# A change to a kernel

A Trainium2 kernel in Tile. Each change is traced through the code before it is run; then its result is given, and at the end why.

## The inputs

From the reference program:

~~~python
D_MODEL = 2048
BATCH = 1
SEQ = 256
DEPTH = 2
N_MIXERS = 2
N_ATTN_LAYERS = (DEPTH + N_MIXERS - 1) // N_MIXERS
N_RNN_LAYERS = DEPTH // N_MIXERS
GRID_W = 64
ROPE_THETA = 10000.0
HEAD_DIM = 128
N_Q_HEADS = D_MODEL // HEAD_DIM
N_KV_HEADS = 4
GQA_GROUP = N_Q_HEADS // N_KV_HEADS
Q_BLOCK = 128
ROPE_AXIS_DIM = HEAD_DIM // 2
ROPE_FREQS = ROPE_AXIS_DIM // 2
QKV_DIM = (N_Q_HEADS + 2 * N_KV_HEADS) * HEAD_DIM
D_RNN = D_MODEL
RNN_BLOCK_W = 256
RNN_BLOCKS = D_RNN // RNN_BLOCK_W
CONV_W = 4
CONV_LEFT = 2
CONV_RIGHT = CONV_W - 1 - CONV_LEFT
LRU_C = 8.0
D_FF = -(-8 * D_MODEL // (3 * 256)) * 256
EPS = 1e-6
kernel_name = "hybrid_axial_gqa_rglru_encoder"
_drawn_inputs = setup_inputs
def setup_inputs(seed: int = 0) -> dict:
    key = jax.random.key(seed)
    ks = jax.random.split(key, 24)
    f32 = jnp.float32
    def nrm(k, shape, fan_in):
        return jax.random.normal(k, shape, f32) * (fan_in ** -0.5)
    def small(k, shape, scale=0.01):
        return jax.random.normal(k, shape, f32) * scale
    u = jax.random.uniform(ks[15], (N_RNN_LAYERS, 2, D_RNN), f32, minval=0.9, maxval=0.999)
    s_lam = u ** (1.0 / LRU_C)
    rnn_lambda = jnp.log(s_lam) - jnp.log1p(-s_lam)
    return {
        "x": jax.random.normal(ks[0], (BATCH, SEQ, D_MODEL), f32),
        "norm_mix": 1.0 + small(ks[1], (DEPTH, D_MODEL), 0.02),
        "norm_ffn": 1.0 + small(ks[2], (DEPTH, D_MODEL), 0.02),
        "attn_w_qkv": nrm(ks[3], (N_ATTN_LAYERS, D_MODEL, QKV_DIM), D_MODEL),
        "attn_q_gain": 1.0 + small(ks[4], (N_ATTN_LAYERS, HEAD_DIM), 0.02),
        "attn_k_gain": 1.0 + small(ks[5], (N_ATTN_LAYERS, HEAD_DIM), 0.02),
        "attn_w_o": nrm(ks[6], (N_ATTN_LAYERS, N_Q_HEADS * HEAD_DIM, D_MODEL), N_Q_HEADS * HEAD_DIM),
        "rnn_w_in": nrm(ks[7], (N_RNN_LAYERS, D_MODEL, 2 * D_RNN), D_MODEL),
        "rnn_conv_w": nrm(ks[8], (N_RNN_LAYERS, CONV_W, D_RNN), CONV_W),
        "rnn_conv_b": small(ks[9], (N_RNN_LAYERS, D_RNN)),
        "rnn_w_a": nrm(ks[10], (N_RNN_LAYERS, 2, RNN_BLOCKS, RNN_BLOCK_W, RNN_BLOCK_W), RNN_BLOCK_W),
        "rnn_b_a": small(ks[11], (N_RNN_LAYERS, 2, D_RNN)),
        "rnn_w_i": nrm(ks[12], (N_RNN_LAYERS, 2, RNN_BLOCKS, RNN_BLOCK_W, RNN_BLOCK_W), RNN_BLOCK_W),
        "rnn_b_i": small(ks[13], (N_RNN_LAYERS, 2, D_RNN)),
        "rnn_lambda": rnn_lambda,
        "rnn_w_out": nrm(ks[14], (N_RNN_LAYERS, D_RNN, D_MODEL), D_RNN),
        "ffn_w_gate": nrm(ks[16], (DEPTH, D_MODEL, D_FF), D_MODEL),
        "ffn_w_up": nrm(ks[17], (DEPTH, D_MODEL, D_FF), D_MODEL),
        "ffn_w_down": nrm(ks[18], (DEPTH, D_FF, D_MODEL), D_FF),
    }
def setup_inputs(seed=0):
    import zlib
    import numpy as np
    out = dict(_drawn_inputs(seed))
    spreads = {}
    factors = {'norm_mix': 3.765,
     'norm_ffn': 2.669,
     'attn_q_gain': 8.0,
     'attn_k_gain': 8.0,
     'rnn_b_a': 44.938,
     'rnn_b_i': 32.626,
     'rnn_conv_b': 3.228}
    for name, (base, spread) in spreads.items():
        noise = np.random.default_rng([zlib.crc32(name.encode()), seed]).standard_normal(out[name].shape)
        drawn = base * np.exp(spread * noise) if base else spread * noise
        out[name] = __import__('jax').numpy.asarray(drawn.astype(out[name].dtype))
    for name, factor in factors.items():
        out[name] = (out[name] * factor).astype(out[name].dtype)
    return out
~~~

## The kernel

This version passes the check below. Parts that the changes do not touch are left out, as marked.

~~~python
from contextlib import ExitStack
from functools import partial
import numpy as np
import concourse.bacc as bacc
import concourse.bass as bass
import concourse.tile as tile
from concourse import mybir
from concourse._compat import with_exitstack
from concourse.bass_utils import run_bass_kernel_spmd
F32 = mybir.dt.float32
F32R = mybir.dt.float32r
AF = mybir.ActivationFunctionType
ALU = mybir.AluOpType
AX = mybir.AxisListType
P = 128
S = 256
D = 2048
KT = D // P
NQ = 16
NKV = 4
GROUP = NQ // NKV
NBLK = 8
# ... lines 23 to 28 stand in the diff
NCOL = D // WIDE
FOUR = WIDE // P
COMMON = {"nsq", "nr", "nrt", "rsq_s", "nj", "ndg", "nrb"}
LOW = {"cb", "xc", "gl"}
EPS = 1e-6
# ... lines 34 to 47 stand in the diff
WHEN_LAST = (5, 9, 13, 17, 19, 20, 21, 24, 24, 25, 26, 27, 33, 39, 39)
# ... lines 49 to 64 stand in the diff
    act, dve, pool, pe, sync = nc.scalar, nc.vector, nc.gpsimd, nc.tensor, nc.sync
    cst = ctx.enter_context(tc.tile_pool(name="cst", bufs=1))
    wp = ctx.enter_context(tc.tile_pool(name="wp", bufs=3))
    xp = ctx.enter_context(tc.tile_pool(name="xp", bufs=16))
    tp = ctx.enter_context(tc.tile_pool(name="tp", bufs=2))
    scope = [tp]
    ps_a = ctx.enter_context(tc.tile_pool(name="ps_a", bufs=4, space=bass.MemoryType.PSUM))
    ps_m = ctx.enter_context(tc.tile_pool(name="ps_m", bufs=4, space=bass.MemoryType.PSUM))
    ffn_scope = ctx.enter_context(ExitStack())
    uid = [0]
    def nm(s):
        uid[0] += 1
        return f"{s}_{uid[0]}"
    def tmp(tag, shape=(P, S), dt=F32, bufs=2):
        pl = tp if tag in COMMON else scope[-2] if tag in LOW else scope[-1]
        return pl.tile(list(shape), dt, tag=tag, name=nm(tag), bufs=bufs)
    newest = {}
    def follow(i, j):
        tc.add_manual_dep(
            i.ins, j.ins.name,
            mybir.DependencyInfo(mybir.DependencyClass.NoSync, mybir.DependencyReason.DATA),
            reason="order",
        )
        return i
    line = {}
    def in_line(eng, i):
        if eng in line:
# ... lines 92 to 95 left out
    def load_half(src, n, pieces=1, then=None, before=None):
        raw = wp.tile([P, HALF, P], F32, tag="raw", name=nm("raw"), bufs=5)
        hi = wp.tile([P, HALF, P], F32R, tag="hi", name=nm("hi"), bufs=5)
        lo = wp.tile([P, HALF, P], F32R, tag="lo", name=nm("lo"), bufs=5)
        newest["load"] = sync.dma_start(out=raw[:, :n, :], in_=src[:, :n, :])
        newest["raw"] = raw
        if then:
            then()
        if before:
            before(raw)
        for i in range(pieces):
            sl = slice(i * n // pieces, (i + 1) * n // pieces)
            newest["tiles"] = hi, lo
            newest["cast"] = in_line("act", act.copy(hi[:, sl, :], raw[:, sl, :]))
            in_line("dve", dve.tensor_tensor(lo[:, sl, :], raw[:, sl, :], hi[:, sl, :].bitcast(F32), ALU.subtract))
        return [(hi[:, i, :], lo[:, i, :]) for i in range(n)]
    def halves(src, kt):
        return [(src[:, a : min(a + HALF, kt), :], min(HALF, kt - a)) for a in range(0, kt, HALF)]
    def wide(name):
        src = w[name]
        return [(src[c, i], HALF) for c in range(src.shape[0]) for i in range(src.shape[1])]
    def pair_plan(steps, together):
        return [(n, (0, 1)) for n in steps[:together]] + [(n, (j,)) for j in range(2) for n in steps[together:]]
    def unit_seven(i):
        return THREE[1:] if i == 0 else THREE
    def unit_plan(i):
        steps = range(KT // 2) if i else FIRST_STEPS
# ... lines 123 to 130 left out
    def ffn_order(l, base):
        units = [wide(f"w_gate{l}"), wide(f"w_up{l}")]
        seq, i = [], 0
        def add(k, cols, forms):
            if k in forms:
                seven_at.append(base + len(seq))
            seq.extend(src[j + k] for src, j in cols)
        for p, n in enumerate(PARTS):
            for _ in range(n // FOUR):
                unit = i // (KT // 2)
                for k, cols in unit_plan(unit):
                    add(k, [(units[j], i) for j in cols], unit_seven(unit))
                i += KT // 2
            down = wide(f"w_down{l}_{p}")
            for c in range(0, len(down), n):
                alone = l == 0 and p == len(PARTS) - 1 and c > 0
                for k, cols in down_plan(n // 2, alone):
# ... lines 148 to 186 stand in the diff
    waiting = []
    def later(delay, fn):
        waiting.append((clock[0] + delay, fn))
    def step():
        clock[0] += 1
        due = [i for i, (t, _) in enumerate(waiting) if t <= clock[0]]
        if due:
            waiting.pop(due[0])[1]()
    def flush():
        while waiting:
# ... lines 197 to 232 stand in the diff
    def square(t):
        return t.rearrange("p c f -> p (c f)")
    coming, ahead = [], []
    def fetch_next():
        if not coming:
            return
        src = order[coming.pop(0) + 1][0]
        t = fp[1].tile([P, HALF, P], F32, tag="sr", name=nm("sr"), bufs=2)
        pool.dma_start(out=t, in_=src)
        pool.dma_start(out=square(t[:, :FOUR, :]), in_=square(src[:, FOUR:, :]), accum_op=ALU.add)
        ahead.append(t)
    def seven_forms():
# ... lines 245 to 249 left out
        xh, xl = (fp[1].tile([P, 3, WIDE], F32R, tag=n, name=nm(n), bufs=1) for n in ("wxh", "wxl"))
# ... lines 251 to 254 left out
        hi, lo = (wp.tile([P, HALF, P], F32R, tag=n, name=nm(n), bufs=5) for n in ("hi", "lo"))
# ... lines 256 to 266 left out
    def x_forms(h0, h1, tag):
        y = fp[0].tile([P, 8, P], F32, tag="tb", name=nm("tb"))
        for i, h in enumerate((h0, h1)):
            o, hi, lo = y[:, 2 * i : 2 * i + 2, :].rearrange("p a t -> p (a t)"), h[:, :S].bitcast(F32), h[:, S:].bitcast(F32)
            dve.tensor_tensor(o, hi, lo, ALU.add)
        for o, a, b in ((4, 1, 3), (5, 0, 4), (6, 0, 1), (7, 2, 5)):
            dve.tensor_tensor(y[:, o, :], y[:, a, :], y[:, b, :], ALU.subtract)
        t = fp[1].tile([P, 2, 4, P], F32R, tag=tag, name=nm(tag), bufs=1)
        act.copy(t[:, 0], y[:, 4:, :])
        dve.tensor_tensor(t[:, 1], y[:, 4:, :], t[:, 0].bitcast(F32), ALU.subtract)
        return [(t[:, 0, i, :], t[:, 1, i, :]) for i in range(4)]
    owed = []
    def settle(n=1):
# ... lines 280 to 286 stand in the diff
            while len(banks[j]) <= a:
                banks[j].append(new_acc())
            return banks[j][a]
        def product(acc, x, wt, last=False):
            for i, (a, b) in enumerate(((x[0], wt[0]), (x[0], wt[1]), (x[1], wt[0]))):
                pe.matmul(acc, a, b, start=id(acc) not in begun, stop=last and i == 2)
                begun.add(id(acc))
            step()
            step()
        def tokens(k, a):
            return [xs[k][:, o + a * P : o + (a + 1) * P] for o in (0, S)]
        seven = [n for n, cols in plan if n in forms]
        for i, (n, cols) in enumerate(plan):
            if n in forms:
# ... lines 301 to 303 left out
                if n == seven[0]:
                    p1, q6, q5, q7 = (ps_m.tile([P, WIDE], F32, tag="pm", name=nm("pm")) for _ in range(4))
# ... lines 306 to 310 left out
                product(q5, s1, t1, last)
                product(q6, s2, t2, last)
                product(bank(0, 1), tokens(2 * n + 1, 1), t4)
                if last:
                    middle(p1, q5, q6, q7)
# ... lines 316 to 321 stand in the diff
                if i:
                    settle()
                hi, lo = (flat(t) for t in newest["tiles"])
                for a in range(2):
                    for k in range(2):
                        product(bank(j, a), tokens(2 * n + k, a), (hi[:, k, :], lo[:, k, :]), end and k == 1)
                if end:
                    done(j, banks[j])
    def merge(p1, q5, q6, q7):
        g, u = (fp[1].tile([P, 2, WIDE], F32, tag=t, name=nm(t), bufs=1) for t in ("fg", "fu"))
        act.copy(g[:, 0, :], p1)
        dve.tensor_tensor(g[:, 1, :], q6, g[:, 0, :], ALU.subtract)
# ... lines 334 to 337 left out
    def three(o, hi, lo, x, start, stop):
        pe.matmul(o, hi, x[:, :S], start=start, stop=False)
        pe.matmul(o, hi, x[:, S:], start=False, stop=False)
        pe.matmul(o, lo, x[:, :S], start=False, stop=stop)
    def sums(acc, wt, xs, k0):
        for k, (hi, lo) in enumerate(wt, k0):
            three(acc, hi, lo, xs[k], k == 0, k == len(xs) - 1)
            step()
    def project_sum(xs):
        bank = new_acc()
        for k0 in range(0, len(xs), HALF):
            sums(bank[:, :S], half(), xs, k0)
        return bank[:, :S], bank[:, S:]
    def project_two(xs, late):
        banks = [new_acc() for _ in range(2)]
        for t in banks:
            sums(t[:, :S], half(), xs, 0)
        rest = [half() for _ in range(2)]
        n = len(xs) - HALF - late
        for t, wt in zip(banks, rest):
            sums(t[:, :S], wt[:n], xs, HALF)
# ... lines 359 to 371 stand in the diff
        return i
    x_tok = cst.tile([P, 2, NCOL, WIDE], F32, tag="x", name="x_tok")
    ident = cst.tile([P, P], F32, tag="ident", name="ident")
    pk = cst.tile([P, PKW], F32, tag="pk", name="pk")
    at = ctx.enter_context(ExitStack())
    ap = at.enter_context(tc.tile_pool(name="ap", bufs=2))
    scope.append(ap)
    xq = [ap.tile([P, 4, S], F32, tag=f"kv{k}", name=f"x{k}", bufs=1) for k in range(KT // 4)]
# ... lines 380 to 391 stand in the diff
    class Norm:
        def __init__(self, gname, gofs, seven=False):
            self.g = (gname, gofs)
            self.seven, self.forms = seven, {}
            self.xs = []
            self.sums = tmp("nsq", (P, 2, NCOL))
        def operand(self, x, wide=False):
            g = col(self.g[0], self.g[1] + len(self.xs))
            t = xp.tile([P, 2 * S], F32R, tag="xg", name=nm("xg"), bufs=16)
            hi, lo = (t[:, o : o + S] for o in (0, S))
            if wide:
                hi, lo = (v.rearrange("p (q t) -> p q t", t=32) for v in (hi, lo))
            i = act.activation(hi, x, AF.Copy, scale=g)
            dve.scalar_tensor_tensor(lo, x, g, hi.bitcast(F32), ALU.mult, ALU.subtract)
            self.xs.append(t)
            return i
        def add(self, c):
            for a in range(2):
                act.activation(tmp("nj", (P, WIDE), mybir.dt.bfloat16, 1), x_tok[:, a, c, :], AF.Square, accum_out=self.sums[:, a, c : c + 1])
            behind = self.finish() if c == NCOL - 1 else None
            for f in turned(x_tok[:, :, c, :], True, behind):
                self.operand(f, True)
            for n in THREE[1:] if self.seven else ():
                if FOUR * c <= 2 * n < FOUR * c + FOUR:
                    self.forms[n] = x_forms(self.xs[2 * n], self.xs[2 * n + 1], f"nf{n}")
        def finish(self):
            ms = tmp("nrt", (P, 2))
# ... lines 419 to 423 left out
        def spread(self):
            dg = tmp("ndg", bufs=1)
            for a in range(2):
                i = dve.tensor_scalar(dg[:, a * P : (a + 1) * P], ident, self.rt[:, a : a + 1], None, ALU.mult)
            def stage():
                pst = ps_m.tile([P, 2 * S], F32, tag="pm", name=nm("pm"))
                for a in range(2):
                    sl = slice(a * P, a * P + P)
                    pe.matmul(pst[:, sl], ones, dg[:, sl], start=True, stop=True)
                self.r = tmp("nrb", bufs=1)
                act.copy(self.r, pst[:, :S])
            later(NORM, stage)
            return i
    def turned(src, both=True, behind=None):
# ... lines 438 to 441 left out
        for q in range(4):
            for i in range(4):
                o, y = f[32 * i : 32 * i + 32, q::4, :, :], b[32 * q : 32 * q + 32, :, i, :]
                y = y.rearrange("p a (k t) -> p a k t", k=FOUR)
                turn = dve.tensor_copy if i % 2 and both else act.copy
# ... lines 447 to 449 left out
        return [f[:, :, k, :] for k in range(FOUR)]
    fp = []
    def open_ffn():
        fp[:] = [ffn_scope.enter_context(tc.tile_pool(name=nm(s), bufs=1)) for s in ("fq", "fp")]
    def rsqrt(v, tag):
        shape = v.shape
        r = tmp(tag, shape)
        t = tmp("rsq_t" if shape[1] == S else "rsq_s", shape)
        table_act(t, v, AF.Ln)
        table_act(r, t, AF.Exp, scale=-0.5)
        dve.tensor_tensor(t, v, r, ALU.mult)
# ... lines 461 to 479 stand in the diff
                g, u = merge(*banks)
                for j, t in enumerate((g, u)):
                    for a in range(2):
                        y = x_tok[:, a, c + j, :]
                        dve.tensor_tensor(y, y, t[:, a, :], ALU.add)
            def done(j, accs):
                for a in range(2):
                    m = 2 if end and c + j == NCOL - 1 else 1
                    for i in range(m):
                        sl = slice(i * WIDE // m, (i + 1) * WIDE // m)
                        y = x_tok[:, a, c + j, sl]
                        dve.tensor_tensor(y, y, accs[a][:, sl], ALU.add)
                        if end:
                            sync.dma_start(out=out[:, a, c + j, sl], in_=y)
                if norm is not None:
                    norm.add(c + j)
# ... lines 496 to 502 left out
    def table_act(*a, **k):
        table_op(act.activation(*a, **k))
# ... lines 505 to 507 left out
    n0 = Norm("norm_mix", 0)
    def load_x(k0, n):
        a = k0 % 4
        sync.dma_start(out=xq[k0 // 4][:, a : a + n, :], in_=w["x"][:, k0 : k0 + n, :])
    def scale_x(i):
        for k in range(2 * i, 2 * i + 2):
# ... lines 514 to 525 stand in the diff
            newest["cast"] = follow(act.activation(o, t, AF.Square, accum_out=msq[:, a, i : i + 1]), newest["cast"])
# ... lines 527 to 675 stand in the diff
        lam = pk[:, PK["lam"] : PK["lam"] + 32]
        e, s, s2, q = (tmp(f"lr{i}", (P, 32), bufs=1) for i in range(4))
        dve.tensor_scalar(s, lam, -1.0, None, ALU.mult)
        dve.tensor_tensor(e, lam, s, ALU.max)
        table_act(e, e, AF.Exp, scale=-1.0)
        dve.tensor_scalar(s2, e, 2.0, None, ALU.add)
        dve.reciprocal(s2, s2)
        dve.tensor_tensor(e, e, s2, ALU.mult)
        dve.tensor_tensor(s2, e, e, ALU.mult)
        dve.tensor_scalar(q, s2, 2.0 / 15.0, 2.0 / 13.0, ALU.mult, ALU.add)
        for d in (11, 9, 7, 5, 3, 1):
            dve.tensor_tensor(q, q, s2, ALU.mult)
            dve.tensor_scalar(q, q, 2.0 / d, None, ALU.add)
        dve.tensor_tensor(q, q, e, ALU.mult)
        dve.scalar_tensor_tensor(q, s, 0.0, q, ALU.max, ALU.add)
# ... lines 691 to 702 stand in the diff
            fetch_next()
        def unit(hid, hid_units, forms, parts, i):
            got = []
            def done(j, accs):
                g, u = got
                for a, acc in enumerate(accs):
                    if j == 0:
                        dve.tensor_tensor(g[:, a, :], acc, g[:, a, :], ALU.add)
                        table_act(g[:, a, :], g[:, a, :], AF.Silu, scale=norm.rt[:, a : a + 1])
                    else:
                        dve.tensor_tensor(u[:, a, :], acc, u[:, a, :], ALU.add)
                        dve.scalar_tensor_tensor(u[:, a, :], u[:, a, :], norm.rt[:, a : a + 1], g[:, a, :], ALU.mult, ALU.mult)
# ... lines 715 to 730 left out
            def split_tiles():
                f = kept["f"][:].rearrange("p q (k t) -> p k q t", k=FOUR)
                h = act_tiles()
                hi, lo = (h[:, :, o : o + S].rearrange("p k (q t) -> p k q t", t=32) for o in (0, S))
# ... lines 735 to 742 left out
        for p, n in enumerate(PARTS):
            hid, units, forms = [], [], {}
# ... lines 745 to 755 left out
    scope.extend([rt.enter_context(tc.tile_pool(name=s, bufs=2)) for s in ("rq", "rp")])
    def conv_branch(ct, accs):
        acc, run = accs
# ... lines 759 to 766 left out
            dve.scalar_tensor_tensor(o, b[:, k : k + S], col("conv_w", KT * k + ct), run, ALU.mult, ALU.add)
        xs = tmp("xs", (P, 2 * S), F32R, bufs=4)
# ... lines 769 to 771 left out
        acc, y = project_sum(nr.xs)
# ... lines 773 to 781 left out
        lo = tmp("glo", (P, 4, P), F32R, bufs=GATE_BUFS)
        hi = tmp("ghi", (P, 4, P), F32R, bufs=GATE_BUFS)
# ... lines 784 to 788 left out
    class Block:
# ... lines 790 to 797 left out
        def gates(self, g):
            b = self.b
            hi, lo = gate_w.pop(4 * b + g)
            pst = ps_m.tile([P, 2 * S], F32, tag="pm", name=nm("pm"))
# ... lines 802 to 808 left out
            for j in range(2):
                bias = col("b_a" if g < 2 else "b_i", (g % 2) * KT + 2 * b + j)
# ... lines 811 to 840 left out
    g_t = sixteen()
    units = [(d, j) for j in range(2) for d in range(2)]
    blk = nxt = None
    for b in range(-1, NBLK):
        blk, nxt = nxt, Block(b + 1) if b + 1 < NBLK else None
        if blk:
            work = [partial(blk.gates, g) for g in range(4)]
            work += [partial(blk.decay, *u) for u in units]
            work += [partial(blk.scan, *u) for u in units]
            work += [blk.gelu] + [partial(blk.finish, j) for j in range(2)]
            when = WHEN_FIRST if not blk.b else WHEN if nxt else WHEN_LAST
            for t, fn in zip(when, work):
                later(t, fn)
        if nxt:
            accs = (project_sum(nr.xs) for _ in range(2)) if blk else project_two(nr.xs, FOUR)
            nxt.xcs = [conv_branch(2 * b + 2 + i, t) for i, t in enumerate(accs)]
            if not blk:
                for g in range(GATE_BUFS):
                    load_gates(g)
# ... lines 860 to 871 stand in the diff
    return np.ascontiguousarray(a.reshape(k // P, P, n // P, P).transpose(2, 1, 0, 3))
def _mixed(a):
# ... lines 874 to 881 stand in the diff
def _consts():
    f = np.float32
    nf = P // 4
    freqs = f(10000.0) ** (-np.arange(nf, dtype=f) / f(nf))
    p = np.array(AXES)
    t = np.arange(S)
    axis, half, fr = p // 64, (p % 64) // 32, freqs[p % 32]
# ... lines 889 to 902 stand in the diff
        1,
    )
# ... lines 905 to 919 stand in the diff
    }
    gates = np.concatenate([inp["rnn_w_a"][0], inp["rnn_w_i"][0]], 0)
    gates = gates.reshape(4, NBLK, 2, P, 2, P).transpose(1, 3, 0, 2, 4, 5)
    arr["w_gates"] = np.ascontiguousarray(gates).reshape(NBLK, P, 16, P)
    for l in range(2):
        arr[f"w_gate{l}"] = _wide(inp["ffn_w_gate"][l])
        arr[f"w_up{l}"] = _wide(inp["ffn_w_up"][l])
        r0 = 0
        for p, n in enumerate(PARTS):
            part = inp["ffn_w_down"][l][r0 * P : (r0 + n) * P]
            arr[f"w_down{l}_{p}"] = _wide(part)
# ... lines 931 to 940 left out
~~~

## The check

Each version is built for the chip and then run in the instruction-level simulator with its race detector on. The run must end, and the outputs must be finite and agree with the reference within bounds. A version can fail by a data race, a semaphore race, a deadlock, NaN or inf, wrong values, a read of memory that it has not written, or a refusal by the build. The simulator fills memory that was never written with NaN and refuses most reads of bytes that still belong to an earlier tile. Tile gives a tile its slot at its first write; tiles of one tag take their slots in the order in which the code first writes them, while other ready work may be reordered; a deadlock over slots is found when the kernel is built. The race detector takes semaphore waits and drains, with what follows from them, as order. Queue order serves between TensorE's matmuls and transposes, except in the row-tile case below; on another engine it does not order a compute instruction's write after an earlier compute instruction's read, whatever the distance. It also counts as data races, when nothing orders them, two engines on one PSUM bank and 32-partition quadrant, reads included; two matmuls from different row tiles of one tiling mode into one bank and quadrant; and two Pool instructions in which different Q7 cores both read or both write the same 16 partitions, the cores being counted from each operand's start partition. A wait on an engine's compute instruction covers its earlier compute instructions. Most reads of SBUF or PSUM bytes last written under another tensor's name are refused, padding included.

## Change 1, to the kernel above

~~~diff
--- before.py
+++ after.py
@@ -23,6 +23,7 @@
 DFF = 5632
 PARTS = [12, 16, 16]
 THREE, TWO, SHORT = (1, 3, 5), (2, 5), 6
+READY = 6
 FIRST_STEPS = (0, 1, 2, 4, 3, 6, 5, 7)
 HALF = 8
 WIDE = 512
@@ -34,14 +35,14 @@
 LRU_C = 8.0
 GRID_W = 64
 WARM = 10
-FIRST = 22
 NORM = 20
-KEYS = (29, 31, 35, 41)
-VALUE = 21
-FIRST_HEAD = (17, 22, 16, 10)
-USUAL = (17, 22, 15, 7)
-LATE = ((17, 22, 15, 12), (10, 23, 15, 13), (7, 16, 16, 9))
-OPERAND = 8
+FIRST = 6
+KEY_SCALE = 12
+KEY_TURN = (22, 26)
+TURN_Q = (20, 40)
+SCORES = (30, 38, 62, 70)
+TURN_P = 16
+VALUES = (62, 94)
 GATE_BUFS = 4
 WHEN = (18, 25, 32, 39, 42, 46, 50, 54, 58, 60, 62, 64, 66, 70, 74)
 WHEN_FIRST = (24, 30, 36, 42) + WHEN[4:]
@@ -49,16 +50,14 @@
 PK = {}
 _o = 0
 for _n, _w in (
-    ("norm_mix", 32), ("gains", 2), ("norm_ffn", 32), ("conv_w", 64), ("conv_b", 16),
+    ("norm_mix", 32), ("norm_ffn", 32), ("conv_w", 64), ("conv_b", 16),
     ("b_a", 32), ("b_i", 32), ("lam", 32),
 ):
     PK[_n] = _o
     _o += _w
 PKW = _o
-PK0 = 34
+PK0 = 32
 AXES = [64 * a + 32 * h + f for h in range(2) for a in range(2) for f in range(32)]
-KEY_TILES = [[(2 * i + k, j) for j in range(NKV) for k in range(2)] for i in range(KT // 2 - 2)]
-KEY_TILES += [[(KT - 4 + k, j + h) for h in range(2) for k in range(4)] for j in (0, 2)]
 @with_exitstack
 def trunk(ctx, tc, w, out):
     nc = tc.nc
@@ -148,39 +147,45 @@
                     add(k, [(down, c + n // 2 * j) for j in cols], down_seven(n // 2, alone))
         ffn_ends.append(base + len(seq))
         return seq
-    order = [(w["w_k"][i], HALF) for i in range(len(KEY_TILES))]
-    order += sum((halves(w["w_qv"][h % 20], KT) for h in range(NQ, NQ + 20)), [])
-    order += wide("w_o")
+    def groups(name, *cols):
+        t = wide(name)
+        return [t[KT // 2 * c + i] for i, c in cols]
+    steps = range(KT // 2)
+    order = groups("w_qkv", *((i, c) for i in steps for c in range(2)))
+    order += groups("w_qkv", *((i, c) for c in range(2, 2 + NQ // FOUR) for i in steps))
+    order += groups("w_o", *((i, c) for i, cols in pair_plan(steps, READY) for c in cols))
+    order += groups("w_o", *((i, c) for c in (2, 3) for i in steps))
     order += ffn_order(0, len(order))
     for b in range(-1, NBLK):
         xin = range(2 * b + 2, 2 * b + 4) if b + 1 < NBLK else []
         yin = range(KT + 2 * b, KT + 2 * b + 2) if b >= 0 else []
         both = [halves(w["w_in"][c], KT) for c in (*xin, *yin)]
         order += [t[i] for i in range(2) for t in both] if b < 0 else sum(both, [])
-    order += wide("w_out")
+    order += groups("w_out", *((i, c) for i, cols in pair_plan(steps, READY) for c in cols))
+    order += groups("w_out", *((i, c) for c in (2, 3) for i in steps))
     order += ffn_order(1, len(order))
     taken = [0]
     def half():
         n = taken[0]
         taken[0] += 1
+        i, v = divmod(n, 2)
         if n == 0:
             load_x(0, 2)
             scale_x(0)
-            return load_half(*order[n], 4, partial(load_x, 2, 2))
-        if n == 1:
-            scale_x(1)
-            return load_half(*order[n], 2)
-        if n < KT // 2:
-            if n % 2 == 0:
-                load_x(2 * n, 4)
-            if n < KT // 2 - 1:
-                scale_x(n)
-        if n == KT // 2 - 2:
-            scale_x(n + 1)
-            load_tables()
-        if n == KT // 2 + 2:
+            return load_half(*order[n], 2, partial(load_x, 2, 2))
+        if n < KT:
+            if v == 1 and i % 2 and i + 1 < KT // 2:
+                load_x(2 * i + 2, 4)
+            if v == 0:
+                scale_x(i)
+            if n == 5:
+                load_tables()
+            if n in (12, 14):
+                load_tokens(n // 2 - 6)
+        if n == KT:
             tiles = load_half(*order[n])
-            token_squares(1)
+            for a in range(2):
+                token_squares(a)
             return tiles
         return load_half(*order[n])
     clock = [0]
@@ -197,36 +202,22 @@
             waiting.pop(0)[1]()
     def new_acc():
         return ps_a.tile([P, 2 * S], F32, tag="acc", name=nm("acc"))
-    def blocks(acc, wt, xs, k0, total=KT):
-        for i in range(0, len(wt), 2):
-            for j in (0, 1):
-                k = k0 + i + j
-                for part in (j, 1 - j):
-                    w, o, x = wt[i + j][part], acc[:, S:] if part else acc, xs[k][:, :S] if part else xs[k]
-                    pe.matmul(o, w, x, start=(k == 0 and not part), stop=(k == total - 1 and not part))
-                step()
-    def project(xs, ready=()):
-        acc = new_acc()
-        for k0 in range(0, len(xs), HALF):
-            blocks(acc, ready.pop(0) if ready else half(), xs, k0, len(xs))
-        return acc
-    def project_tokens(xs, ready=0, close=None):
+    def token_half(accs, xs, k0):
+        half()
+        hi, lo = (flat(t) for t in newest["tiles"])
+        end = k0 + 2 == KT
+        for k, a in ((0, 0), (1, 0), (0, 1), (1, 1)) if end else ((0, 0), (0, 1), (1, 0), (1, 1)):
+            xh, xl = (xs[k0 + k][:, o + a * P : o + (a + 1) * P] for o in (0, S))
+            for n, (x, wt) in enumerate(((xh, hi), (xh, lo), (xl, hi))):
+                pe.matmul(
+                    accs[a], x, wt[:, k, :], start=(k0 + k == 0 and n == 0), stop=(end and k == 1 and n == 2)
+                )
+            step()
+            step()
+    def project_tokens(xs):
         accs = [new_acc() for _ in range(2)]
         for k0 in range(0, len(xs), 2):
-            if close is not None and k0 == ready:
-                flush()
-                close()
-            half()
-            hi, lo = (t.rearrange("p (k c) f -> p k (c f)", k=2) for t in newest["tiles"])
-            end = k0 + 2 == len(xs)
-            for k, a in ((0, 0), (1, 0), (0, 1), (1, 1)) if end else ((0, 0), (0, 1), (1, 0), (1, 1)):
-                xh, xl = (xs[k0 + k][:, o + a * P : o + (a + 1) * P] for o in (0, S))
-                for n, (x, wt) in enumerate(((xh, hi), (xh, lo), (xl, hi))):
-                    pe.matmul(
-                        accs[a], x, wt[:, k, :], start=(k0 + k == 0 and n == 0), stop=(end and k == 1 and n == 2)
-                    )
-                step()
-                step()
+            token_half(accs, xs, k0)
         return accs
     def flat(t):
         return t.rearrange("p (k c) f -> p k (c f)", k=2)
@@ -280,7 +271,7 @@
         while owed and n:
             owed.pop(0)()
             n -= 1
-    def project_pair(xs, forms, plan, middle, done):
+    def project_pair(xs, forms, plan, middle, done, ready=None):
         banks = [[], []]
         begun = set()
         def bank(j, a):
@@ -316,6 +307,9 @@
                 continue
             if len(cols) == 1:
                 settle(-1)
+                if ready:
+                    ready()
+                    ready = None
             end = n == plan[-1][0]
             for j in cols:
                 half()
@@ -359,13 +353,6 @@
         for t, wt in zip(banks, rest):
             sums(t[:, :S], wt[n:], xs, HALF + n)
             yield t[:, :S], t[:, S:]
-    def evac(acc, tag, after=None):
-        t = tmp(tag, bufs=3 if tag == "hy" else 2)
-        i = act.copy(t, acc[:, S:])
-        if after is not None:
-            newest["cast"] = follow(i, after)
-        dve.tensor_tensor(t, acc[:, :S], t, ALU.add)
-        return t
     def split(dst, src):
         i = dve.tensor_copy(dst[:, :S], src)
         dve.tensor_tensor(dst[:, S:], src, dst[:, :S].bitcast(F32), ALU.subtract)
@@ -380,12 +367,12 @@
     x_sb = [xq[k // 4][:, k % 4, :] for k in range(KT)]
     cn = ap.tile([P, 2 * S], F32, tag="cn", name="cn", bufs=1)
     ones = cst.tile([P, P], F32, tag="ones", name="ones")
+    gn = ap.tile([P, 2, P], F32, tag="gn", name="gn", bufs=1)
     act.dma_start(out=pk[:, :PK0], in_=w["pk"][:, :PK0])
     pool.memset(ones, 1.0)
     idle = ps_m.tile([P, P], F32, tag="pm", name=nm("pm"))
     for i in range(WARM):
         pe.matmul(idle, ones, ones, start=True, stop=True)
-    rope_c, rope_s = cn[:, :S], cn[:, S : 2 * S]
     def col(name, i):
         o = PK[name] + i
         return pk[:, o : o + 1]
@@ -461,19 +448,15 @@
         dve.scalar_tensor_tensor(t, t, -0.5, r, ALU.mult, ALU.mult)
         dve.scalar_tensor_tensor(r, t, 1.5, r, ALU.add, ALU.mult)
         return r
-    def output(xs, norm=None, end=False, ready=0, close=None):
-        for c in range(NCOL):
-            accs = project_tokens(xs, ready, None if c else close)
+    def output(xs, norm, ready):
+        def done(c, accs):
             for a, acc in enumerate(accs):
-                n = 2 if end and c == NCOL - 1 else 1
-                for i in range(n):
-                    sl = slice(i * WIDE // n, (i + 1) * WIDE // n)
-                    y = x_tok[:, a, c, sl]
-                    dve.tensor_tensor(y, y, acc[:, sl], ALU.add)
-                    if end:
-                        sync.dma_start(out=out[:, a, c, sl], in_=y)
-            if norm is not None:
-                norm.add(c)
+                y = x_tok[:, a, c, :]
+                dve.tensor_tensor(y, y, acc, ALU.add)
+            norm.add(c)
+        project_pair(xs, {}, pair_plan(range(KT // 2), READY), None, done, ready)
+        for c in (2, 3):
+            done(c, project_tokens(xs))
     def down(n, xs, forms, norm=None, end=False):
         for c in (0, 2):
             def middle(*banks):
@@ -514,12 +497,12 @@
             j = n0.operand(x_sb[k])
             if i:
                 follow(j, newest["cast"])
-    eb = ap.tile([P, S], F32, tag="eb", name="eb", bufs=1)
     ebt = ap.tile([P, 2], F32, tag="ebt", name="ebt", bufs=1)
     msq = ap.tile([P, 2, 2], F32, tag="msq", name="msq", bufs=1)
-    gq = ap.tile([P, 1], F32, tag="gq", name="gq", bufs=1)
-    rope = []
+    tabs = [ap.tile([P, 2, 2, P], F32, tag=f"rope{k}", name=f"rope{k}", bufs=1) for k in range(2)]
     r_t = []
+    def load_tokens(a):
+        follow(sync.dma_start(out=x_tok[:, a], in_=w["xt"][:, a]), newest["load"])
     def token_squares(a):
         for i in range(2):
             t, o = (v.rearrange("p c f -> p (c f)") for v in (x_tok[:, a, 2 * i : 2 * i + 2, :], xq[2 * a + i]))
@@ -527,149 +510,139 @@
     def load_tables():
         sync.dma_start(out=cn, in_=w["cn"][:, : 2 * S])
         sync.dma_start(out=ident, in_=w["cn"][:, 2 * S :])
-        dve.tensor_scalar(gq, col("gains", 0), float(P) ** -0.5, None, ALU.mult)
-        tabs = [ap.tile([P, S], F32, tag=f"rope{k}", name=f"rope{k}", bufs=1) for k in range(2)]
-        for t, src in zip(tabs, (rope_c, rope_s)):
-            act.activation(t, src, AF.Copy, scale=gq)
-        for src in (rope_c, rope_s):
-            act.activation(src, src, AF.Copy, scale=col("gains", 1))
-        rope.extend([tabs, (rope_c, rope_s)])
+        sync.dma_start(out=gn, in_=w["gn"])
+        act.mul(gn[:, 0, :], gn[:, 0, :], float(P) ** -0.5)
+        for i, t in enumerate(tabs):
+            g = gn[:, i : i + 1, :].broadcast_to([P, 4, P])
+            dve.tensor_tensor(t[:].rearrange("p s a f -> p (s a) f"), cn[:].rearrange("p (s f) -> p s f", s=4), g, ALU.mult)
     def first_rms():
         ms = tmp("ms0", (P, 2), bufs=1)
         dve.tensor_tensor(ms, msq[:, :, 0], msq[:, :, 1], ALU.add)
         dve.tensor_scalar(ebt, ms, EPS / D, EPS * EPS, ALU.mult, ALU.add)
-        dg = eb
-        for a in range(2):
-            dve.tensor_scalar(dg[:, a * P : (a + 1) * P], ident, ebt[:, a : a + 1], None, ALU.mult)
         dve.tensor_scalar(ms, ms, 1.0 / D, EPS, ALU.mult, ALU.add)
         r_t.append(rsqrt(ms, "rt0"))
-        keys_values()
-        pst = ps_m.tile([P, 2 * S], F32, tag="pm", name=nm("pm"))
+    def heads(t):
+        return t.rearrange("p (h f) -> p h f", h=FOUR)
+    def squares(accs):
+        ms = tmp("hms", (P, 2, FOUR))
+        for a, acc in enumerate(accs):
+            for h in range(FOUR):
+                act.activation(tmp("hj", (P, P), mybir.dt.bfloat16, 1), heads(acc)[:, h, :], AF.Square, accum_out=ms[:, a, h : h + 1])
+        return ms
+    def rope(accs, tab):
+        q = tmp("hq", (P, 2, WIDE))
+        for a, acc in enumerate(accs):
+            t = tmp("hb", (P, FOUR, 2, P // 2))
+            c = tab[:, 0, a : a + 1, :].broadcast_to([P, FOUR, P])
+            s = tab[:, 1, a : a + 1, :].broadcast_to([P, FOUR, P]).rearrange("p h (i f) -> p h i f", i=2)
+            dve.tensor_tensor(heads(q[:, a, :]), heads(acc), c, ALU.mult)
+            dve.tensor_tensor(t[:, :, ::-1, :], acc.rearrange("p (h i f) -> p h i f", h=FOUR, i=2), s, ALU.mult)
+            dve.tensor_tensor(q[:, a, :], q[:, a, :], t[:].rearrange("p h i f -> p (h i f)"), ALU.add)
+        return q
+    def head_rms(ms):
+        v = tmp("hv", (P, 2, FOUR))
         for a in range(2):
-            sl = slice(a * P, a * P + P)
-            pe.matmul(pst[:, sl], ones, dg[:, sl], start=True, stop=True)
-        act.copy(eb, pst[:, :S])
-    k_acc = [new_acc() for _ in range(NKV)]
-    for chunk in KEY_TILES:
-        wt = half()
-        for i in range(0, HALF, 2):
-            blocks(k_acc[chunk[i][1]], wt[i : i + 2], n0.xs, chunk[i][0])
+            dve.tensor_scalar(v[:, a, :], ms[:, a, :], 1.0 / P, ebt[:, a : a + 1], ALU.mult, ALU.add)
+        return rsqrt(v, "hf")
+    def turn_heads(src, i, dst):
+        pst = ps_m.tile([P, 2, S], F32, tag="pm", name=nm("pm"))
+        for h in range(2):
+            for a in range(2):
+                o = (2 * i + h) * P
+                pe.transpose(pst[:, h, a * P : (a + 1) * P], src[:, a, o : o + P], ident)
+        act.copy(dst[:, 0], pst)
+        dve.tensor_tensor(dst[:, 1], pst, dst[:, 0].bitcast(F32), ALU.subtract)
+    kT, vt = [], []
+    def keys(accs):
+        ms = squares(accs)
+        k = rope(accs, tabs[1])
+        def scale():
+            f = head_rms(ms)
+            y = k[:].rearrange("p a (h f) -> p a h f", h=FOUR)
+            for a in range(2):
+                dve.tensor_tensor(y[:, a], y[:, a], f[:, a, :].rearrange("p (h o) -> p h o", o=1).broadcast_to([P, FOUR, P]), ALU.mult)
+        later(KEY_SCALE, scale)
+        for i in range(2):
+            t = ap.tile([P, 2, 2, S], F32R, tag=f"kv{i}", name=f"kv{i}", bufs=1)
+            kT.extend((t[:, 0, h, :], t[:, 1, h, :]) for h in range(2))
+            later(KEY_TURN[i], partial(turn_heads, k, i, t))
+    def values(accs):
+        vt.extend(ap.tile([P, 2, WIDE], F32R, tag=f"kv{i}", name=f"kv{i}", bufs=1) for i in (2, 3))
+        for a, acc in enumerate(accs):
+            r = r_t[0][:, a : a + 1]
+            act.activation(vt[0][:, a, :], acc, AF.Copy, scale=r)
+            dve.scalar_tensor_tensor(vt[1][:, a, :], acc, r, vt[0][:, a, :].bitcast(F32), ALU.mult, ALU.subtract)
+    kv = [[new_acc() for _ in range(2)], [ps_m.tile([P, WIDE], F32, tag="pm", name=nm("pm")) for _ in range(2)]]
+    for k0 in range(0, KT, 2):
+        for accs in kv:
+            token_half(accs, n0.xs, k0)
+            if k0 == KT - 2 and accs is kv[0]:
+                keys(accs)
     later(FIRST, first_rms)
-    def rope_sum(y, tabs, dst, eng=pool):
-        c, s = tabs
-        b = tmp("hb")
-        for i in range(2):
-            j = 1 - i
-            eng.tensor_tensor(b[64 * j : 64 * j + 64], y[64 * i : 64 * i + 64], s[64 * i : 64 * i + 64], ALU.mult)
-        eng.tensor_tensor(dst, y, c, ALU.mult)
-        eng.tensor_tensor(dst, dst, b, ALU.add)
-    def key(h, acc):
-        y = evac(acc, "hy", newest["cast"])
-        sq = tmp("hsq" if h < 2 else "hq")
-        act.activation(sq, y, AF.Square)
-        pair = tmp("pr", (P, 2, S)) if h % 2 == 0 else None
-        kf.extend([pair[:, i, :] for i in range(2)] if pair is not None else [])
-        rope_sum(y, rope[1], kf[h], dve if h < 2 else pool)
-        def stage():
-            pst = ps_m.tile([P, 2 * S], F32, tag="pm", name=nm("pm"))
-            pe.matmul(pst[:, :S], ones, sq, start=True, stop=True)
-            v = tmp("fg")
-            dve.scalar_tensor_tensor(v, pst[:, :S], 1.0 / P, eb, ALU.mult, ALU.add)
-            dve.tensor_tensor(kf[h], kf[h], rsqrt(v, "fu"), ALU.mult)
-            split(kT[h], kf[h])
-        later(KEYS[h], stage)
-    kf = []
-    kT, vt = [], []
-    def keys_values():
-        for h in range(NKV):
-            kv = ap.tile([P, 2, 2 * S], F32R, tag=f"kv{h}", name=f"kv{h}", bufs=1)
-            kT.append(kv[:, 0, :])
-            vt.append(kv[:, 1, :].rearrange("p (a b d) -> p a b d", a=2, b=2))
-    first_value = [half() for _ in range(2)]
-    follow(sync.dma_start(out=x_tok, in_=w["xt"]), newest["load"])
-    for h in range(NKV):
-        if h == 2:
-            token_squares(0)
-        key(h, k_acc[h])
-    def value(h, acc):
-        t = evac(acc, "hy")
-        def stage():
-            pst = ps_m.tile([P, 2 * S], F32, tag="pm", name=nm("pm"))
+    later(FIRST + 1, partial(values, kv[1]))
+    def attend(g, accs):
+        ms = squares(accs)
+        q = rope(accs, tabs[0])
+        f = head_rms(ms)
+        dst = o_t[g]
+        pT = {}
+        qs = {}
+        def turn_q(i):
+            qs[i] = tmp("qs", (P, 2, 2, S), F32R)
+            turn_heads(q, i, qs[i])
+        def scores(h):
+            sc = ps_m.tile([P, 2, S], F32, tag="pm", name=nm("pm"))
+            qt, kt = qs[h // 2], kT[g]
             for a in range(2):
-                pe.transpose(pst[:, a * P : (a + 1) * P], t[:, a * P : (a + 1) * P], ident)
-            for a in range(2):
-                src, r = pst[:, a * P : (a + 1) * P], r_t[0][:, a : a + 1]
-                act.activation(vt[h][:, 0, a, :], src, AF.Copy, scale=r)
-                dve.scalar_tensor_tensor(vt[h][:, 1, a, :], src, r, vt[h][:, 0, a, :].bitcast(F32), ALU.mult, ALU.subtract)
-        later(VALUE, stage)
-    for h in range(NKV):
-        value(h, project(n0.xs, first_value))
-    sync.dma_start(out=pk[:, PK0:], in_=w["pk"][:, PK0:])
-    def attend(h, acc, dst):
-        late = h >= NQ - 1
-        eng = dve if late else pool
-        d_sum, d_sc, d_turn, d_val = LATE[h - NQ] if h >= NQ - 3 else USUAL if h else FIRST_HEAD
-        g = h // GROUP
-        y = evac(acc, "hy")
-        q = tmp("hq")
-        rope_sum(y, rope[0], q, eng)
-        qs = tmp("qs", (P, 2 * S), F32R)
-        def operand():
-            i = split(qs, q)
-            if "mx" in newest:
-                follow(i, newest["mx"])
-        ms = tmp("ms", (P, 2))
-        def sums():
-            yt = ps_m.tile([P, 2, P], F32, tag="pm", name=nm("pm"))
-            for a in range(2):
-                pe.transpose(yt[:, a, :], y[:, a * P : (a + 1) * P], ident)
-            for a in range(2):
-                act.activation(yt[:, a, :], yt[:, a, :], AF.Square, accum_out=ms[:, a : a + 1])
-        def scores():
-            sc = ps_m.tile([P, 2, S], F32, tag="pm", name=nm("pm"))
-            for a in range(2):
-                three(sc[:, a, :], qs[:, a * P : (a + 1) * P], qs[:, S + a * P : S + (a + 1) * P], kT[g], True, True)
-            v = tmp("hv2", (P, 2))
-            dve.scalar_tensor_tensor(v, ms, 1.0 / P, ebt, ALU.mult, ALU.add)
-            f = rsqrt(v, "hf2")
+                hi, lo = (qt[:, i, h % 2, a * P : (a + 1) * P] for i in range(2))
+                for n, (x, y) in enumerate(((hi, kt[0]), (hi, kt[1]), (lo, kt[0]))):
+                    pe.matmul(sc[:, a, :], x, y, start=n == 0, stop=n == 2)
             mx = tmp("mx", (P, 2))
             dve.tensor_reduce(mx, sc, AX.X, ALU.max, negate=True)
-            newest["mx"] = dve.tensor_tensor(mx, mx, f, ALU.mult)
+            dve.tensor_tensor(mx, mx, f[:, :, h], ALU.mult)
             pr = tmp("pr", (P, 2, S))
             sm = tmp("sm", (P, 2))
             for a in range(2):
                 o = slice(a, a + 1)
-                table_act(pr[:, a, :], sc[:, a, :], AF.Exp, bias=mx[:, o], scale=f[:, o], accum_out=sm[:, o])
+                table_act(pr[:, a, :], sc[:, a, :], AF.Exp, bias=mx[:, o], scale=f[:, a, h : h + 1], accum_out=sm[:, o])
             rs = tmp("rs", (P, 2))
             dve.reciprocal(rs, sm)
             for a in range(2):
-                eng.tensor_scalar(pr[:, a, :], pr[:, a, :], rs[:, a : a + 1], 1.0, ALU.mult, ALU.mult)
+                pool.tensor_scalar(pr[:, a, :], pr[:, a, :], rs[:, a : a + 1], 1.0, ALU.mult, ALU.mult)
             def turn():
                 pt = ps_m.tile([P, 2, S], F32, tag="pm", name=nm("pm"))
                 for b in range(2):
                     for a in range(2):
                         pe.transpose(pt[:, b, a * P : (a + 1) * P], pr[:, a, b * P : (b + 1) * P], ident)
-                pT = [tmp(f"pT{b}", (P, 2 * S), F32R) for b in range(2)]
+                p = pT[h] = tmp("pT", (P, 2, 2, S), F32R)
+                act.copy(p[:, 0], pt)
+                dve.tensor_tensor(p[:, 1], pt, p[:, 0].bitcast(F32), ALU.subtract)
+            later(TURN_P, turn)
+        def weigh(i):
+            po = ps_m.tile([P, 2, S], F32, tag="pm", name=nm("pm"))
+            for h in range(2):
+                p = pT.pop(2 * i + h)
                 for b in range(2):
-                    act.copy(pT[b][:, :S], pt[:, b, :])
-                    dve.tensor_tensor(pT[b][:, S:], pt[:, b, :], pT[b][:, :S].bitcast(F32), ALU.subtract)
-                def values():
-                    po = ps_m.tile([P, 2 * S], F32, tag="pm", name=nm("pm"))
-                    for b in range(2):
-                        three(po[:, :S], vt[g][:, 0, b, :], vt[g][:, 1, b, :], pT[b], b == 0, b == 1)
-                    split(dst, po[:, :S])
-                later(d_val, values)
-            later(d_turn, turn)
-        later(OPERAND, operand)
-        later(d_sum, sums)
-        later(d_sc, scores)
+                    hi, lo = (t[:, b, g * P : (g + 1) * P] for t in vt)
+                    for n, (x, y) in enumerate(((hi, p[:, 0, b]), (hi, p[:, 1, b]), (lo, p[:, 0, b]))):
+                        pe.matmul(po[:, h, :], x, y, start=b == 0 and n == 0, stop=b == 1 and n == 2)
+            hi, lo = (dst[:, 2 * i : 2 * i + 2, o : o + S] for o in (0, S))
+            act.copy(hi, po)
+            dve.tensor_tensor(lo, po, hi.bitcast(F32), ALU.subtract)
+        for i in range(2):
+            later(TURN_Q[i], partial(turn_q, i))
+        for h in range(FOUR):
+            later(SCORES[h], partial(scores, h))
+        for i in range(2):
+            later(VALUES[i], partial(weigh, i))
     def act_tiles():
         return xp.tile([P, FOUR, 2 * S], F32R, tag="act", name=nm("act"), bufs=4)
     def sixteen():
         return [t[:, i, :] for t in (act_tiles() for _ in range(KT // FOUR)) for i in range(FOUR)]
-    o_t = sixteen()
-    for h in range(NQ):
-        attend(h, project(n0.xs), o_t[h])
+    o_t = [act_tiles() for _ in range(KT // FOUR)]
+    for g in range(NKV):
+        attend(g, project_tokens(n0.xs))
+    sync.dma_start(out=pk[:, PK0:], in_=w["pk"][:, PK0:])
     cs = cst.tile([P, 32], F32, tag="cs", name="cs")
     ncs = cst.tile([P, 32], F32, tag="ncs", name="ncs")
     def decay_constants():
@@ -691,12 +664,13 @@
         dve.tensor_scalar(cs, q, LRU_C, None, ALU.mult)
         dve.tensor_scalar(ncs, q, -LRU_C, None, ALU.mult)
     def end_attention():
+        flush()
         decay_constants()
         at.close()
         scope.pop()
         open_ffn()
     nf = Norm("norm_ffn", 0, True)
-    output(o_t, nf, ready=KT - 2, close=end_attention)
+    output([t[:, i, :] for t in o_t for i in range(FOUR)], nf, end_attention)
     def ffn(norm, nxt):
         coming[:] = [k for k in seven_at if taken[0] <= k < ffn_ends[taken[0] > ffn_ends[0]]]
         for _ in range(2):
@@ -860,12 +834,13 @@
         if blk:
             blk.ys = [gelu_branch(2 * b + i) for i in range(2)]
     def end_recurrence():
+        flush()
         rt.close()
         del scope[-2:]
         ln_exp_tables()
         open_ffn()
     nf = Norm("norm_ffn", KT, True)
-    output(g_t, nf, ready=KT - 2, close=end_recurrence)
+    output(g_t, nf, end_recurrence)
     ffn(nf, None)
 def _tiles(a):
     k, n = a.shape
@@ -874,8 +849,10 @@
     n = a.shape[-1]
     return a.reshape(-1, n // WIDE, FOUR, 4, 32).swapaxes(2, 3).reshape(-1, n // WIDE, WIDE)
 def _wide(a):
+    return _groups(_mixed(a).reshape(a.shape))
+def _groups(a):
     k, n = a.shape
-    a = _mixed(a).reshape(k // P // 2, 2, P, n // WIDE, WIDE).transpose(3, 0, 2, 1, 4)
+    a = a.reshape(k // P // 2, 2, P, n // WIDE, WIDE).transpose(3, 0, 2, 1, 4)
     return np.ascontiguousarray(a).reshape(n // WIDE, k // P // 2, P, HALF, P)
 def _feat(a):
     return a.reshape(-1, P).T
@@ -889,14 +866,15 @@
     pos = np.where(axis[:, None] == 0, (t // GRID_W)[None, :], (t % GRID_W)[None, :]).astype(f)
     ang = pos * fr[:, None]
     sgn = np.where(half == 0, f(1.0), f(-1.0))[:, None]
+    def by_token(a):
+        return a.T.reshape(2, P, P).transpose(1, 0, 2).reshape(P, S)
     eye = np.eye(P, dtype=f)
-    return np.ascontiguousarray(np.concatenate([np.cos(ang), np.sin(ang) * sgn, eye], 1).astype(f))
+    return np.ascontiguousarray(np.concatenate([by_token(np.cos(ang)), by_token(np.sin(ang) * sgn), eye], 1).astype(f))
 def kernel(**inp):
     inp = {k: np.asarray(v) for k, v in inp.items()}
     pk = np.concatenate(
         [
-            _feat(inp["norm_mix"]), np.stack([inp["attn_q_gain"][0], inp["attn_k_gain"][0]], 1)[AXES],
-            _feat(inp["norm_ffn"]), _feat(inp["rnn_conv_w"][0]),
+            _feat(inp["norm_mix"]), _feat(inp["norm_ffn"]), _feat(inp["rnn_conv_w"][0]),
             _feat(inp["rnn_conv_b"][0]), _feat(inp["rnn_b_a"][0]), _feat(inp["rnn_b_i"][0]),
             _feat(inp["rnn_lambda"][0]),
         ],
@@ -905,15 +883,14 @@
     w_qkv = inp["attn_w_qkv"][0]
     heads = np.arange((NQ + NKV) * P).reshape(-1, P)[:, AXES].reshape(-1)
     w_qk, w_v = w_qkv[:, heads], w_qkv[:, (NQ + NKV) * P :]
-    w_k = w_qk[:, NQ * P :].reshape(KT, P, NKV, P)
-    w_k = np.ascontiguousarray(np.stack([np.stack([w_k[k, :, j] for k, j in c], 1) for c in KEY_TILES]))
+    gains = np.stack([inp["attn_q_gain"][0], inp["attn_k_gain"][0]])[:, AXES]
     arr = {
         "x": np.ascontiguousarray(inp["x"][0].reshape(S, KT, P).transpose(2, 1, 0)),
         "xt": np.ascontiguousarray(_mixed(inp["x"][0]).reshape(2, P, NCOL, WIDE).transpose(1, 0, 2, 3)),
         "pk": np.ascontiguousarray(pk),
         "cn": _consts(),
-        "w_qv": _tiles(np.concatenate([w_qk[:, : NQ * P], w_v], 1)),
-        "w_k": w_k,
+        "gn": np.ascontiguousarray(np.broadcast_to(gains, (P, 2, P))),
+        "w_qkv": _groups(np.concatenate([w_qk[:, NQ * P :], w_v, w_qk[:, : NQ * P]], 1)),
         "w_o": _wide(inp["attn_w_o"][0]),
         "w_in": _tiles(inp["rnn_w_in"][0]),
         "w_out": _wide(inp["rnn_w_out"][0]),
~~~

### Trace

1. Inventory, in diff order.
 - Constants: `READY = 6`, `FIRST = 6`, `KEY_SCALE = 12`, `KEY_TURN`, `TURN_Q`, `SCORES`, `TURN_P`, `VALUES`. `gains` leaves `PK`, `PK0` becomes 32, and `KEY_TILES` goes.
 - `order`: `w_qkv` tiles (keys and values interleaved, then four query groups), with `w_o`/`w_out` in pair order.
 - `half()`: new x, table and token load points; `token_squares` for both a at n == 16.
 - `blocks`, `project` and `evac` go, and `token_half` is split out. `project_pair` gains `ready`.
 - `gn` is a new [P,2,P] tile. `rope_c/rope_s`, `eb` and `gq` go. `tabs` is [P,2,2,P] twice.
 - `output` goes through `project_pair`.
 - `first_rms` is shortened. `squares`, `rope`, `head_rms`, `turn_heads`, `keys` and `values` are new, using tags `hms`, `hj`, `hq`, `hb`, `hv`, `hf` and `kv0..3`.
 - `attend` works on a group of four heads, using ps_m banks and tags `qs`, `mx`, `pr`, `sm`, `rs`, `pT`.
 - `flush()` moves into the two end functions. Host packing changes to match.

2. Constants and `PK`. norm_mix is 32 wide, so `PK0 = 32` covers exactly columns 0 to 31, which `operand` reads through `col`. The rest of `pk` is loaded after the attend loop. `nf.add` reads norm_ffn columns later than that in code order. Closed.

3. `order` against `half`. The kv loop makes 8 × 2 = 16 calls, n = 0..15: key tile i, then value tile i. The order lists `for i in steps for c in range(2)`, which is the same sequence. Query groups follow as c = 2..5 with 8 tiles each, matching four `project_tokens`. For `w_o`, `pair_plan` gives n = 0..5 with columns 0 and 1, then n = 6,7 for column 0 and n = 6,7 for column 1, then columns 2 and 3. `output` consumes them in that order.

4. x loads. `load_x(0,2)` and `load_x(2,2)` come at n = 0. At v == 1 and odd i (n = 3, 7, 11), `load_x(4,4)`, `(8,4)` and `(12,4)` are issued. `scale_x(2)` is called at n = 4, after n = 3; `scale_x(6)` at n = 12, after n = 11. Every x tile is loaded before its scaling.

5. PSUM in the kv phase. `kv[0]` takes two ps_a banks and `kv[1]` two ps_m banks, beside the released `idle`. Each accumulator is one bank of 2 KiB, starts at k == 0 and stops on its last matmul. Since `start=` is used once per bank, the clearing over the bank (the Trainium skill, PSUM page) harms nothing.

6. Timing after the kv loop. Question: does each delayed stage run after the writers of what it reads? `keys(accs)` is called after `kv[0]`'s last `token_half`, before `kv[1]`'s. Call that clock T.
 - `later(KEY_SCALE, scale)` gives T+12.
 - `turn_heads` gets T+22 and T+26.
 - `kv[1]`'s last `token_half` runs four (k, a) pairs with `step()` twice each, so the clock is T+8.
 - `later(FIRST, first_rms)` gives T+14, and `later(FIRST + 1, ...)` gives T+15.

7. Then `attend(0, project_tokens(n0.xs))` begins. `half()` at n = 16 loads the tile and calls `token_squares(0)` and `(1)`, which write `msq`. Four (k, a) pairs follow with two steps each: T+9, T+10, T+11, T+12. At T+12, `due` holds only `scale`, which is popped and traced. `first_rms` is traced at T+14, one pair later.

8. What does `scale` read? `f = head_rms(ms)`, and `head_rms` issues `dve.tensor_scalar(v[:, a, :], ms[:, a, :], 1.0 / P, ebt[:, a : a + 1], ALU.mult, ALU.add)`. `ebt` is the `ap` tile with tag `ebt`, bufs=1. Its only printed writer is `dve.tensor_scalar(ebt, ms, EPS / D, EPS * EPS, ...)` inside `first_rms`. The omitted lines around `table_act` stand before the tile is created.

9. Could anything shift that order? `step` tests `t <= clock[0]` and pops the first due item. T+12 is met strictly before T+14, and nothing else is waiting that could hold `scale` back. `flush` is not called in this phase. `half` and `load_half` do not call `step` in their printed lines. So the read of `ebt` is traced before any write of it. Dependencies follow code order, so the later write is ordered after the read rather than before it. The tile has no slot or data at that read. This is a failure on every schedule.

10. `values` at T+15 reads `r_t[0]`, appended at T+14. Its tiles `kv2` and `kv3` follow the junk squares that `token_squares` wrote into `xq[2]` and `xq[3]` at n = 16. That order is sound.

11. Attention stages. A group lasts 8 × 8 = 64 steps. `scores` at 30, 38, 62, 70 follow `turn_q` at 20 and 40; `turn` lands at 46, 54, 78, 86. `weigh(0)` ties with `scores(2)` at 62 and goes at 63, after both its turns; `weigh(1)` comes at 94. With two buffers, `qs`, `pr`, `pT` and `hf` release before their third user. `f` lives to 70, and its third allocation is at 128.

12. Output. The pair part takes 6 × 16 = 96 steps and reads k up to 11. Group 2's last `weigh` falls near output step 30, before n = 5 reads k = 10, 11 at step 80. `end_attention` flushes before k = 12..15 are read. Nothing fails here.

13. Operands. `rope` reads at most one PSUM tensor per VectorE instruction, and `pool.tensor_scalar` touches only `pr` in SBUF. Both are legal by the engine rules.

14. Weighing. One fault is certain: the key scaling at T+12 reads `ebt`, which `first_rms` fills only at T+14. The forecast is a read of never-written memory. A refusal at trace time, or NaN appearing downstream, would be the same fault reported otherwise.

Verdict before the run: it reads memory that it has not written, or goes out of bounds (chance of passing: 4 in 100).

### Result

The version read memory that it had not written, or went out of bounds.

~~~text
RuntimeError: Attempt to read data for sbuf tensor ebt_103 (id: 16) accessed memory that's uninitialized
~~~

## Trying a fix

Steps 6 to 9 found it. `ebt_103` is the [P, 2] tile `ebt`. `scale`, traced at T+12, reads it in `head_rms`, while its only writer in `first_rms` comes at T+14. A repair must trace the writer first; `KEY_SCALE` can move inside the gap before `KEY_TURN`, leaving `first_rms` alone.

~~~diff
--- before.py
+++ after.py
@@ -38,5 +38,5 @@
 NORM = 20
 FIRST = 6
-KEY_SCALE = 12
+KEY_SCALE = 16
 KEY_TURN = (22, 26)
 TURN_Q = (20, 40)
~~~

`first_rms` falls at T+14, `values` at T+15, `scale` at T+16 and the key turns at T+22 and T+26, so both `ebt` and the scaled keys are written before their readers. One stage per step leaves no tie here. No tile, bank or byte is added. The remaining risk is a later fault in the new attention groups or output that this early stop hid; the counts there look sound. Chance of passing: 82 in 100.

The patched version passed the check.

The run confirms that `KEY_SCALE = 16` cures the fault, with no order beyond the missing one and no tile or part of the change given up; the patched version was not run on a chip. No later fault showed in attention or output. "its only writer in `first_rms`" should read the only printed writer, since some lines are left out. No other printed place needs mending.

## Why change 1 failed

Dependencies follow the order in which instructions are written, so Tile orders a later write after the read rather than before it. That rule comes from Tile's tracking, and `step` sets the written order by taking the first stage that is due.

Before the change, `first_rms` and the key stages were queued at one clock value, because `half()` and `key` do not step. `FIRST = 22` was smaller than every entry of `KEYS`. The change queues the key stage eight steps earlier than `first_rms`, so comparing bare delays no longer gives the order.

A chip would be harmed: `ebt` would hold leftover bytes, and they would enter every key's scale (not run).

The trace in hindsight. Steps 6 to 9 decided it, and their two due times hold on recount.

Step 9 holds in "The tile has no slot or data at that read": Tile gives a tile its slot at its first write, and that write is traced after the read.

The first result settles step 14's doubt whether this would show as a refusal at trace time or as NaN: the read itself is rejected in the run. Step 8 set aside the omitted lines around `table_act` by their place in the code, which is sound for `ebt`. Step 7 lists only four clock values for its four pairs; at two steps each they run from T+9 to T+16, which leaves its two due times as they are. The other timings recount correctly for group 0, among them the turns at 46, 54, 78 and 86; in a later group `scores(0)` ties with the earlier group's `weigh(1)` and goes one step later, as does its turn. A group still lasts 64 steps and the output pair part 96.

Step 13 is loose in "touches only `pr` in SBUF": `pool.tensor_scalar` also reads `rs[:, a : a + 1]`, an SBUF tile too, so its conclusion that no PSUM operand reaches Pool stands. The trace named no second fault, and the patched version showed none.

To carry over. When work is queued by delay, count each delay from the clock value at its own `later` call, and check that `step` takes every stage reading a shared tile after the stage that writes it, ties included, especially when one call is moved ahead of other stepped work.
